# A change to a kernel

A Trainium2 kernel in raw Bass. Each change is traced through the code before it is run; then its result is given, and at the end why.

## The inputs

From the reference program:

~~~python
D_MODEL = 1024
BATCH = 1
SEQ = 256
DEPTH = 1
HEAD_DIM = 64
BRANCH_WIDTH = D_MODEL // 2
N_BRANCHES = 4
N_HEADS = BRANCH_WIDTH // HEAD_DIM
SSM_HEADS = N_HEADS
SSM_GROUPS = 2
SSM_STATE = 128
SSM_CONV = 4
SSM_CHUNK = 256
SSM_BC = SSM_GROUPS * SSM_STATE
SSM_CONV_DIM = BRANCH_WIDTH + 2 * SSM_BC
MOBA_BLOCK = 256
MOBA_TOPK = 3
MOBA_Q_CHUNK = 64
FOX_Q_BLOCK = 128
SWA_WINDOW = 128
SWA_KV_HEADS = 2
REL_BUCKETS = 32
REL_MAX_EXACT = REL_BUCKETS // 2
REL_MAX_DISTANCE = 1024
N_BIAS_HEADS = 2 * N_HEADS
D_FF = 256 * math.ceil(8 * D_MODEL / 3 / 256)
NORM_EPS = 1e-6
SPLIT_SIZES = (
    BRANCH_WIDTH,
    SSM_CONV_DIM,
    SSM_HEADS,
    3 * BRANCH_WIDTH,
    3 * BRANCH_WIDTH,
    N_HEADS,
    BRANCH_WIDTH,
    2 * SWA_KV_HEADS * HEAD_DIM,
    N_BRANCHES * D_MODEL,
)
D_IN_PROJ = sum(SPLIT_SIZES)
SPLIT_POINTS = [int(v) for v in np.cumsum(SPLIT_SIZES)[:-1]]
CHUNK = 64
Q_BLOCK = 128
N_MIX_HEADS = D_MODEL // HEAD_DIM
RWKV_DECAY_LORA = 64
def setup_inputs(seed=0):
    out = dict(first_inputs(seed))
    for name, value in second_inputs(seed + 1).items():
        if name != "x":
            out[name + "_2"] = value
    return out
def setup_inputs(seed=0):
    import zlib
    import numpy as np
    out = dict(_drawn_inputs(seed))
    spreads = {}
    factors = {'conv_b': 3.3,
     'sinks': 2.795,
     'rwkv_w2_2': 6.622,
     'rwkv_a0_2': 4.159,
     'rwkv_k_k_2': 118.866,
     'rwkv_k_a_2': 3.15,
     'rwkv_gn_g_2': 15.496,
     'rwkv_gn_b_2': 39.949,
     'mla_q_norm_g_2': 8.0,
     'mla_kv_norm_g_2': 8.0,
     'mla_q_qk_g_2': 8.0,
     'mla_k_qk_g_2': 8.0,
     'gdn_o_norm_g_2': 13.124,
     'ln_ffn_g_2': 3.564,
     'rwkv_r_k_2': 4.069}
    for name, (base, spread) in spreads.items():
        noise = np.random.default_rng([zlib.crc32(name.encode()), seed]).standard_normal(out[name].shape)
        drawn = base * np.exp(spread * noise) if base else spread * noise
        out[name] = jnp.asarray(drawn.astype(out[name].dtype))
    for name, factor in factors.items():
        out[name] = (out[name] * factor).astype(out[name].dtype)
    return out
~~~

## The kernel

This version passes the check below. Parts that the changes do not touch are left out, as marked.

~~~python
from contextlib import ExitStack
import concourse.bass as bass
from concourse import mybir
F32 = mybir.dt.float32
F32R = mybir.dt.float32r
I32 = mybir.dt.int32
ALU = mybir.AluOpType
ACT = mybir.ActivationFunctionType
AX_X = mybir.AxisListType.X
P = 128
S = 256
TT = S // P
D = 1024
KD = D // P
HD = 64
NH = 8
BW = 512
# ... lines 18 to 24 left out
MH, QK, NOPE, ROPE = 4, 96, 64, 32
# ... lines 26 to 41 left out
JOBS = [("in1", i, j) for i in range(11) for j in range(2)]
# ... lines 43 to 49 left out
JOB_AT = {j: k for k, j in enumerate(JOBS)}
SPLIT_IN2 = 3
SPLIT = ("in1", "branch", "out1", "ffn1", "down1", "out2", "ffn2", "down2")
PIECE = 2048
PIECES = [(n, i, j) for n, i, w in CHUNKS if n in SPLIT or (n == "in2" and i < SPLIT_IN2)
          for j in range(-(-w // PIECE))]
_first = PIECES.index(("out2", 0, 0))
PIECES[_first:_first + 4] = [("out2", i, j) for j in range(2) for i in range(2)]
# ... lines 58 to 64 stand in the diff
           ("q_norm", 2), ("kv_norm", 1), ("g_conv", 36), ("g_alog", 1), ("g_dtb", 1), ("o_norm", 1),
           ("q_qk", 96), ("k_qk", 96), ("w2a2", 384), ("g2", 384), ("uq", 768), ("ukv", 512),
           ("inv_freq", 16), ("strict", 128), ("incl", 128), ("levels", LEVELS * 128), ("blockones", 128), ("pair_rows", 384)]
CONSTS = [("ident", 128), ("causal", 256), ("ssd_mask", 384), ("mla_mask", 256), ("ones", 256)]
# ... lines 69 to 74 left out
    return out, at
PCOL, NP1 = columns(PARAMS)
# ... lines 77 to 83 stand in the diff
def weight_slots(kind, index):
    k = CHUNK_AT[kind, index]
# ... lines 86 to 91 left out
def ring(names, banks, start=0):
    return [(name, banks[(start + k) % len(banks)]) for k, name in enumerate(names)]
HIGH = [4, 5, 6, 7]
# ... lines 95 to 101 stand in the diff
FILLS += ring([("mla_ss",), ("lora", 0), ("lora", 1), ("lora", 2), ("lora", 3), ("rw_g", 0), ("rw_g", 1),
               ("mla_q", 0), ("mla_q", 1), ("mla_kv", 0), ("mla_kv", 1), ("kk_ss",)]
# ... lines 104 to 137 left out
def build(nc, x, weights, params, params2, consts, tables, rel_bias, norm_final, positions, table_dram, out):
    with ExitStack() as ctx:
        def sb(name, shape, dt=F32):
            return ctx.enter_context(nc.sbuf_tensor(name, shape, dt))
        sems = {}
        def sem(name):
            if name not in sems:
                sems[name] = ctx.enter_context(nc.semaphore(name))
            return sems[name]
# ... lines 147 to 150 left out
        def over(name, place, at, shape):
            return nc.alloc_sbuf_tensor_at(name, [P] + shape, F32R, offset=places[place] + 4 * at)
# ... lines 153 to 155 left out
        HN = placed("HN", [P, TT, D])
        HT = placed("HT", [P, KD, S])
        PRM = sb("PRM", [P, NP1])
        CST = sb("CST", [P, NC])
        NF = sb("NF", [P, D])
# ... lines 161 to 163 left out
        STAT = sb("STAT", [P, 64])
        SM8 = placed("SM8", [P, 1792])
        DECAY_PARTS = over("DECAY_PARTS", "SM8", 1280, [512])
# ... lines 167 to 170 left out
        ARENA = placed("ARENA", [P, 26112])
# ... lines 172 to 176 left out
        W_LOW = [[over(f"W_LOW{b}{i}", "ARENA", at, [PIECE]) for i, at in enumerate(ats)]
                 for b, ats in enumerate(((12288, 24064), (4096, 6144), (6912, 8960)))]
        HID1_HIGH, HID1_LOW = over("HID1_HIGH", "ARENA", 0, [FF1_KT, S]), over("HID1_LOW", "ARENA", 16384, [FF1_KT, S])
        HID2_HIGH, HID2_LOW = over("HID2_HIGH", "ARENA", 8192, [FF2_KT, S]), over("HID2_LOW", "ARENA", 16384, [FF2_KT, S])
        OUT2_PARTS = [(over(f"OUT2_HIGH{i}", "ARENA", a, [PIECE]), over(f"OUT2_LOW{i}", "ARENA", b, [PIECE]))
# ... lines 182 to 187 stand in the diff
            n = 1
            for v in shape:
                n *= v
            a = ARENA[:, at:at + n]
            if len(shape) == 2:
                a = a.rearrange("p (a b) -> p a b", a=shape[0])
            return a
        def prm(name, j=0, n=1):
            a = PCOL[name][0] + j
            return PRM[:, a:a + n]
# ... lines 198 to 204 left out
        def cst(name):
            a, b = CCOL[name]
            return CST[:, a:b]
# ... lines 208 to 211 left out
        ident = cst("ident")
# ... lines 213 to 216 left out
        XBC = area(8192, 8, S)
        CQ1, CK1 = area(10240, 4, S), area(11264, 4, S)
# ... lines 219 to 225 stand in the diff
        CB = area(20992, 2, 384)
        XDT = area(21760, TT, BW)
        SB_, PB_, PT_ = area(22784, 2, 384), area(23552, 2, 384), area(24320, 2, 384)
        YT_HIGH = [over(f"YT_HIGH{i}", "ARENA", at, [4, S]) for i, at in enumerate((8192, 9216))]
        YT_LOW = [over(f"YT_LOW{i}", "ARENA", at, [4, S]) for i, at in enumerate((16384, 22016))]
# ... lines 231 to 266 left out
        VM = area(19008, TT, MH * HD)
        SQQ = area(19520, 8, QK)
        QTm, KTm = area(20288, MH, S), area(21312, MH, S)
        COS, SIN, ROT = area(22336, TT, 16), area(22368, TT, 16), area(19520, 4, 128)
        YM = NF[:, 0:512].rearrange("p (t w) -> p t w", t=TT)
        YT2 = HT
        HF2 = area(24576, 2, 512)
        BK = [ctx.enter_context(nc.psum_tensor(f"bank{i}", [P, 512], F32)) for i in range(8)]
# ... lines 275 to 278 left out
        def fill_arrived(eng, name):
            eng.wait_ge(sem("fills_written"), FILL_AT[name] + 1)
            return bank_of(name)
        def fill_out(ins, name):
            ins.then_inc(sem(f"fill_out{FILLS[FILL_AT[name]][1]}"), 1)
        def wait_fill_out(eng, name):
            f = FILL_AT[name]
            eng.wait_ge(sem(f"fill_out{FILLS[f][1]}"), FILL_USES[f] + 1)
        def job_arrived(eng, job):
            eng.wait_ge(sem("jobs_written"), JOB_AT[job] + 1)
            return job_bank(job)
        def job_out(ins, job):
            ins.then_inc(sem(f"job_out{JOB_AT[job] % 4}"), 1)
        def wait_job_out(eng, job):
            j = JOB_AT[job]
            eng.wait_ge(sem(f"job_out{j % 4}"), j // 4 + 1)
# ... lines 295 to 315 left out
        def wait_piece_used(eng, k):
            kind, i, j = PIECES[k]
            if (kind, i) in TOKEN_CHUNKS and j == 0:
                eng.wait_ge(sem("first_halves"), TOKEN_CHUNKS.index((kind, i)) + 1)
            elif kind in ("ffn1", "ffn2", "in1", "in2"):
                eng.wait_ge(sem("jobs_written"), JOB_AT[kind, i, j] + 1)
            elif kind == "branch":
                eng.wait_ge(sem("jobs_written"), JOB_AT[kind, i, 2 * j + 1] + 1)
            elif kind in ("out1", "out2"):
                eng.wait_ge(sem("jobs_written"), JOB_AT[kind, i, 1] + 1)
# ... lines 326 to 335 left out
        def wait_gate_piece_used(eng, p):
            i, j = GATE_PIECES[p]
            if j == 3:
                eng.wait_ge(sem("jobs_written"), JOB_AT["gate", i, 1] + 1)
            else:
# ... lines 341 to 346 stand in the diff
        @block.sync
        def _(sp):
            for k, (kind, i, width) in enumerate(CHUNKS):
                if k >= NRING:
                    was, n = CHUNKS[k - NRING][0:2]
                    if (was, n, 0) in PIECE_AT:
                        sp.wait_ge(sem("pieces_split"), max(PIECE_AT[p] for p in PIECES if p[:2] == (was, n)) + 1)
                    else:
                        sp.wait_ge(sem("jobs_written"), max(JOB_AT[j] for j in JOBS if j[:2] == (was, n)) + 1)
# ... lines 356 to 382 left out
        NEGM, RSUM, RREC, ESINK = [STAT[:, 8 + 4 * i:12 + 4 * i].rearrange("p (u t) -> p u t", u=2) for i in range(4)]
# ... lines 384 to 394 left out
        def _(pe):
# ... lines 396 to 402 left out
            def open_fill(name):
                f = state["fill"]
                assert FILLS[f][0] == name, (FILLS[f], name)
                b = FILLS[f][1]
                if FILL_USES[f]:
                    pe.wait_ge(sem(f"fill_out{b}"), FILL_USES[f])
                return BK[b]
# ... lines 410 to 544 left out
            def row_of(h, n, sign):
                a = ident if sign > 0 else negident[:, :]
# ... lines 547 to 608 stand in the diff
                w = gate_parts(p)[0:2]
                for tt in range(TT):
                    if j == 0:
                        o = open_job(("gate", i, tt))
                        state["job"] += (1 if tt == 0 else -1)
                    else:
                        o = job_bank(("gate", i, tt))
                    ins = product3(o[:, :], [[part[:, k, tt * P:(tt + 1) * P] for k in (2 * j, 2 * j + 1)] for part in first],
                                   [[part[:, k, :] for k in range(2)] for part in w], first=(j == 0), last=(j == 3))
                    if j == 3:
                        close_job(ins)
                if j < 3:
                    ins.then_inc(sem("gate_pieces_read"), 1)
            for i in range(3, 10):
                wait_job_out(pe, ("in1", i, 0))
                wait_job_out(pe, ("in1", i, 1))
# ... lines 625 to 654 stand in the diff
                        o = open_job(("branch", i, 2 * dc + tt))
# ... lines 656 to 665 stand in the diff
                for b in range(4):
                    f = FILL_AT[fills, b]
                    pe.wait_ge(sem(f"fill_out{FILLS[f][1]}"), FILL_USES[f])
# ... lines 669 to 802 left out
            filler(0)
            for b in range(4):
# ... lines 805 to 811 stand in the diff
                if u > NU:
                    values(u - 1)
# ... lines 814 to 817 left out
                    if last:
                        close_fill(ins)
# ... lines 820 to 826 stand in the diff
            o = open_fill(("g_ss",))
            row_sums(o[:, 0:P], GSQ[0])
            close_fill(row_sums(o[:, P:2 * P], GSQ[1]))
# ... lines 830 to 849 left out
            for spots in head_pairs("by_b"):
                for o, n, m, c, h in spots:
                    pb, t = place(h)
                    pe.matmul(o[:, n * S:n * S + P], A3[pb:pb + HD, t, c * P:(c + 1) * P],
                              R3[pb:pb + HD, t, c * P:(c + 1) * P], start=True, stop=True)
                for q in range(2):
                    for o, n, m, c, h in spots:
                        pb, t = place(h)
# ... lines 858 to 871 left out
            for spots in head_pairs("by_k"):
                for o, n, m, c, h in spots:
                    pb, t = place(h)
# ... lines 875 to 901 left out
            def outputs(names, parts, state_q, state):
                for o, t, last in tile_slots(names):
                    for c in range(2):
                        for n, (a, b) in enumerate(parts):
                            for h in (2 * t, 2 * t + 1):
                                pb = HD * (h % 2)
# ... lines 908 to 915 left out
            def carried(name, keys):
                banks = open_halves((name, 0), (name, 1))
                for h in range(RH):
                    pb, t = place(h)
# ... lines 920 to 923 left out
            def inner_products(gs):
                banks = open_halves(("gqk", gs[0]), ("gqk", gs[1]))
                for n in range(2):
                    for o, g in zip(banks, gs):
                        m, c, h = PLACES[2 * g + n]
                        pb, t = place(h)
# ... lines 930 to 943 left out
            def rwkv_between(lv):
# ... lines 945 to 959 left out
                else:
# ... lines 961 to 967 left out
                    for spots in head_pairs("gkk"):
                        for q in range(2):
                            for o, n, m, c, h in spots:
                                pb, t = place(h)
# ... lines 972 to 977 left out
            def delta_between(lv):
                if lv == 1:
                    wait_fill_out(pe, ("sa", 0))
                    o = open_fill(("st",))
                    for h in range(RH):
                        pb, t = place(h)
# ... lines 984 to 1099 left out
            for h in range(RH):
                pb, t = place(h)
# ... lines 1102 to 1151 left out
        def _(act):
# ... lines 1153 to 1192 left out
            def scale_second(m):
                act.wait_ge(sem("token_scales"), 2 * TOKEN_NORMS[m] + 2)
                src, scale = (HN, TWO_SCALES[:, 1, 1:2]) if m == 2 else (X, RSTD[:, 1:2])
                act.activation(HN[:, 1, 512:D], src[:, 1, 512:D], ACT.Copy, scale=scale).then_inc(sem("hn1_second"), 1)
            def split_high(k):
                if k >= len(PIECES):
                    return
                kind, i, _ = PIECES[k]
                slot, turn = weight_slots(kind, i)
                act.wait_ge(sem(f"weights_in{slot}"), 16 * turn)
                if PIECES[k] == ("in2", 0, 0):
                    act.wait_ge(sem("hidden_split"), FF1_CHUNKS)
                elif PIECES[k] == ("in2", 0, 1):
                    fill_arrived(act, ("down1", 3))
                elif PIECES[k][0:2] in (("down1", 5), ("down2", 7)):
                    wait_piece_used(act, k - (3 if PIECES[k] in OWN_PARTS else 2))
                elif k >= 2 and kind != "out2":
                    wait_piece_used(act, k - 2)
                act.activation(piece_parts(k)[0], piece_source(k), ACT.Copy).then_inc(sem("pieces_high"), 1)
# ... lines 1212 to 1229 left out
            def gate_high(p):
                if p >= len(GATE_PIECES):
                    return
                slot, turn = weight_slots("gate", GATE_PIECES[p][0])
                act.wait_ge(sem(f"weights_in{slot}"), 16 * turn)
                if p >= 2:
                    wait_gate_piece_used(act, p - 2)
                high, _, src = gate_parts(p)
                act.activation(high, src, ACT.Copy).then_inc(sem("gate_high"), 1)
            def conv_tap(n, release=True):
# ... lines 1240 to 1252 left out
                if half and release:
                    act.wait_ge(sem("conv_tap"), n + 1)
                    act.sem_inc(sem(f"job_out{JOB_AT[job] % 4}"), 1)
# ... lines 1256 to 1270 left out
            def flat(t):
                return t.rearrange("p a b -> p (a b)")
# ... lines 1273 to 1293 left out
            act.activation(EALOG[0:NH, :], prm("a_log")[0:NH, :], ACT.Exp).then_inc(sem("a_ready"), 1)
# ... lines 1295 to 1310 left out
            def exps(u):
                br, h = ALL_UNITS[u]
# ... lines 1313 to 1322 stand in the diff
                    return
                if br == 3:
                    act.activation(ESINK[:, u % 2, :], NEGM[:, u % 2, :], ACT.Exp, bias=prm("sinks", h))
                for tt, (c0, c1) in enumerate(((0, P), (P, 384))):
                    ins = act.activation(p[:, c0:c1], s[:, c0:c1], ACT.Exp, bias=NEGM[:, u % 2, tt:tt + 1],
                                         scale=-1.0, accum_out=RSUM[:, u % 2, tt:tt + 1])
                ins.then_inc(sem("probs_ready"), 1)
            def take_probs_T(u):
                if ALL_UNITS[u][0] == 0:
# ... lines 1332 to 1382 stand in the diff
                    .then_inc(sem("operand_high"), 1)
            out1 = PIECE_AT["out1", 0, 0]
# ... lines 1385 to 1446 left out
            act.activation(levels[HD:P, 0:5, 0:HD], levels[HD:P, 0:5, HD:P], ACT.Copy).then_inc(sem("selectors_by_act"), 1)
# ... lines 1448 to 1639 left out
        def _(dve):
            steps = [0]
            def link(ins):
                steps[0] += 1
                ins.then_inc(sem("dve_steps"), 1)
                dve.wait_ge(sem("dve_steps"), steps[0])
            def bc(ap, shape):
                return ap.to_broadcast(shape)
            def flat(t):
                return t.rearrange("p a b -> p (a b)")
            def token_scale(m, tt):
# ... lines 1651 to 1672 left out
                dve.tensor_scalar(HN[:, tt, 0:n], src[:, tt, 0:n], scale, None, ALU.mult).then_inc(sem(f"hn{tt}_ready"), 1)
# ... lines 1674 to 1770 left out
            dve.tensor_scalar(DECAY, SPX[:, 0:S], EALOG[0:NH, :], -1.0, ALU.mult, ALU.mult).then_inc(sem("dt_ready"), 1)
# ... lines 1772 to 1799 left out
            def gate_low(p):
                if p >= len(GATE_PIECES):
                    return
                dve.wait_ge(sem("gate_high"), p + 1)
                high, low, src = gate_parts(p)
                dve.tensor_tensor(low, src, high.bitcast(F32), ALU.subtract).then_inc(sem("gate_split"), 1)
# ... lines 1806 to 1811 left out
            def bias_scores(u):
                br, h = ALL_UNITS[u]
                dve.wait_ge(sem("scores_written"), u + 1)
                if u >= 2:
                    dve.wait_ge(sem("probs_ready"), u - 1)
                o, s = BK[4 + u % 2], SB_[:, u % 2, :]
# ... lines 1818 to 1882 stand in the diff
                    job = ("branch", i, j)
                    if tt and (i, dc) != (3, 1):
                        split_low(PIECE_AT["branch", i, dc] + 2)
# ... lines 1886 to 1889 left out
                    if n >= 2:
                        dve.wait_ge(sem("mixed_by_pool"), n - 1)
# ... lines 1892 to 1898 stand in the diff
                operand_high_arrived()
                fill_out(dve.tensor_tensor(flat(OVER_HN[:, 2 * b:2 * b + 2, :]), bank_of(("mix_T", b))[:, :],
                                           flat(OVER_HT[:, 2 * b:2 * b + 2, :]).bitcast(F32), ALU.subtract), ("mix_T", b))
# ... lines 1902 to 1926 left out
            for c in range(FF1_CHUNKS):
# ... lines 1928 to 1938 left out
                dve.sem_inc(sem(f"job_out{JOB_AT['ffn1', c, 1] % 4}"), 1)
# ... lines 1940 to 1945 left out
            for b in range(4):
# ... lines 1947 to 1951 left out
                dve.tensor_tensor(HN[:, tt, cols], X[:, tt, cols], NF[:, cols], ALU.mult).then_inc(sem("x_gained"), 1)
# ... lines 1953 to 2025 left out
            dve.tensor_tensor(E3[:, :, :], GM[:, :, :], LW[:, :, :], ALU.subtract).then_inc(sem("decay_sums"), 1)
# ... lines 2027 to 2044 left out
            dve.tensor_scalar(QKSS, QKSS, 1.0 / QK, EPS, ALU.mult, ALU.add).then_inc(sem("qk_means"), 1)
# ... lines 2046 to 2247 left out
            def delta_between(lv):
# ... lines 2249 to 2267 left out
                elif lv == 4:
                    wait_fill_out(dve, ("gn_ss",))
                    dve.reciprocal(NROWS, NROWS).then_inc(sem("norm_rows"), 1)
# ... lines 2271 to 2296 left out
            dve.reciprocal(GROWS, GROWS).then_inc(sem("norm_rows"), 1)
# ... lines 2298 to 2325 left out
            dve.reciprocal(KROWS, KROWS).then_inc(sem("norm_rows"), 1)
# ... lines 2327 to 2330 left out
            for name, tiles in ((("o_r", 0), (0, 1)), (("o_r", 1), (2,))):
# ... lines 2332 to 2338 left out
                dve.sem_inc(sem(f"fill_out{FILLS[FILL_AT[name]][1]}"), 1)
            last_low(2)
            wait_piece_used(dve, PIECE_AT["out2", 1, 0])
# ... lines 2342 to 2360 left out
        def _(pool):
# ... lines 2362 to 2370 left out
            pool.dma_start(table_dram, PT_[0:2 * NH, 0, :].unsqueeze(1).to_broadcast([2 * NH, P, 384])).then_inc(sem("table_stored"), 16)
            pool.wait_ge(sem("table_stored"), 16)
            def load_bias(n):
                row, heads, at, used = BIAS_LOADS[n]
                if used:
                    pool.wait_ge(sem("scores_read"), used)
                diagonal = bass.AP(tensor=table_dram.tensor, offset=table_dram.offset + row * P * 384 + P - 1,
                                   ap=[[383, P], [P * 384, heads], [1, S]])
                pool.dma_start(HEAD_BIAS[:, at:at + heads, :], diagonal).then_inc(sem(f"bias_in{n}"), 16)
            load_bias(0)
            wait_fill_out(pool, ("cb", 0))
            wait_fill_out(pool, ("cb", 1))
# ... lines 2383 to 2393 stand in the diff
                    n = 4 * i + j - 4
                    wait_job_out(pool, ("branch", i, j))
                    mix = HN[:, tt, dc * 512:(dc + 1) * 512]
# ... lines 2397 to 2493 left out
        "gate": lambda i: k_tiles(splits["gate"][:, i * 512:(i + 1) * 512]),
        "branch": lambda i: k_tiles(a["w_branch"][0, i]),
# ... lines 2496 to 2549 left out
    after = np.where(key >= t, 0.0, NEG)
# ... lines 2551 to 2570 left out
~~~

## The check

Each version is built for the chip and then run in the instruction-level simulator with its race detector on. The run must end, and the outputs must be finite and agree with the reference within bounds. A version can fail by a data race, a semaphore race, a deadlock, NaN or inf, wrong values, a read of memory that it has not written, or a refusal by the build. The simulator fills memory that was never written with NaN and refuses most reads of bytes that still belong to an earlier tile. The race detector takes semaphore waits and drains, with what follows from them, as order. Queue order serves between TensorE's matmuls and transposes, except in the row-tile case below; on another engine it does not order a compute instruction's write after an earlier compute instruction's read, whatever the distance. It also counts as data races, when nothing orders them, two engines on one PSUM bank and 32-partition quadrant, reads included; two matmuls from different row tiles of one tiling mode into one bank and quadrant; and two Pool instructions in which different Q7 cores both read or both write the same 16 partitions, the cores being counted from each operand's start partition. A wait on an engine's compute instruction covers its earlier compute instructions. Most reads of SBUF or PSUM bytes last written under another tensor's name are refused, padding included.

## Change 1, to the kernel above

~~~diff
--- before.py
+++ after.py
@@ -58,7 +58,7 @@
 PIECE_AT = {p: k for k, p in enumerate(PIECES)}
 GATE_PIECE = 2 * 512
 GATE_PIECES = [(i, j) for i in range(8) for j in range(4)]
-BIAS_LOADS = [(0, 8, 0, 0), (8, 4, 0, 20), (12, 4, 4, 24)]
+BIAS_LOADS = [(0, 8, 0, 0), (8, 2, 0, 20), (12, 2, 2, 20), (10, 2, 4, 24), (14, 2, 6, 24)]
 PARAMS = [("norm_mix", 8), ("norm_ffn", 8), ("ln_mix", 8), ("ln_ffn", 8), ("conv_w", 32), ("conv_b", 8),
           ("ssm_norm", 4), ("dt_bias", 1), ("a_log", 1), ("forget_bias", 1), ("sinks", 8), ("d_skip", 8)]
 PARAMS2 = [("mu", 11), ("w0", 3), ("a0", 3), ("k_k", 3), ("k_a", 3), ("r_k", 3), ("gn_g", 3), ("gn_b", 3),
@@ -77,7 +77,9 @@
 P2COL, NP2 = columns(PARAMS2)
 CCOL, NC = columns(CONSTS)
 TCOL, NT = columns(TABLES)
-UNITS = [(b, h) for b in (2, 0, 1, 3) for h in range(NH)]
+UNITS = [(b, h) for b, heads in ((2, range(NH)), (0, range(NH)), (1, range(NH)), (3, (0, 5, 1, 4, 2, 7, 3, 6)))
+         for h in heads]
+NP = len(UNITS) // 2
 TWO_PI_A, TWO_PI_B, TWO_PI_C = 6.28125, 0.0019340515136718750, 1.2556659146e-06
 ROUND = 12582912.0
 E_HALF = 0.6065306597126334
@@ -95,7 +97,7 @@
 ALL8 = [4, 5, 6, 7, 0, 1, 2, 3]
 FILLS = norm_fills(0) + [(("table",), 4)]
 FILLS += [(("dt_T",), 5), (("xs_T", 0), 6), (("xs_T", 1), 7), (("cb", 0), 4), (("cb", 1), 5)]
-FILLS += [(("y_T", i, b), 4 + 2 * (i % 2) + b) for i in range(4) for b in range(2)]
+FILLS += [(("y_T", 0, b), JOB_AT["gate", 6, b] % 4) for b in range(2)]
 FILLS += [(("mix_T", b), 4 + b) for b in range(4)]
 FILLS += norm_fills(1) + [(("down1", b), 4 + b) for b in range(4)]
 FILLS += norm_fills(2)
@@ -182,6 +184,7 @@
                       for i, (a, b) in enumerate(((3584, 5632), (7680, 22016), (15872, 17920), (19968, 22016)))]
         OWN_PARTS = {("down1", 5, 0): (over("DOWN1_HIGH", "HT", 0, [PIECE]), over("DOWN1_LOW", "ARENA", 22016, [PIECE])),
                      ("down2", 7, 1): (over("DOWN2_HIGH", "HT", 0, [PIECE]), over("DOWN2_LOW", "HN", 0, [PIECE])),
+                     ("branch", 0, 1): (over("BRANCH_HIGH", "ARENA", 14336, [PIECE]), over("BRANCH_LOW", "HT", 0, [PIECE])),
                      ("in2", 0, 0): (over("LATENT_HIGH", "ARENA", 5632, [PIECE]), over("LATENT_LOW", "ARENA", 7680, [PIECE])),
                      ("in2", 0, 1): (over("KEY_HIGH", "ARENA", 0, [1280]), over("KEY_LOW", "ARENA", 1280, [1280]))}
         def area(at, *shape):
@@ -219,7 +222,7 @@
         BQ1, BK1 = area(12288, 4, S), area(13312, 4, S)
         DQ1, DK1 = area(14336, 4, S), area(15360, S)
         CV1, BV1, DV1 = area(15616, TT, BW), area(16640, TT, BW), area(17664, TT, P)
-        YB = [HN[:, 0, :].rearrange("p (t w) -> p t w", t=TT)] + [area(17920 + 1024 * i, TT, BW) for i in range(3)]
+        YB = [HN[:, 0, :].rearrange("p (t w) -> p t w", t=TT)] + [area(17920 + 1024 * i, 4, S) for i in range(3)]
         SILZ = HN[:, 1, :].rearrange("p (t w) -> p t w", t=TT)
         HEAD_BIAS = HT
         GATE_HIGH = [over(f"GATE_HIGH{i}", "ARENA", 8192 + GATE_PIECE * i, [2, 512]) for i in range(2)]
@@ -341,6 +344,12 @@
                 eng.wait_ge(sem("gate_pieces_read"), 3 * i + j + 1)
         def attention_units(n):
             return sum(1 for b, _ in ALL_UNITS[:n] if b != 0)
+        def state_units(n):
+            return n - attention_units(n)
+        def group(u):
+            return u // 2 if u < NU else NP + u - NU
+        def probsT_bank(u):
+            return BK[4 if u == NU - 1 else 6]
         ALL_UNITS = UNITS + [(4, h) for h in range(MH)]
         NU = len(UNITS)
         block = ctx.enter_context(nc.Block())
@@ -547,62 +556,92 @@
                 return a[0:NH, h:h + 1].to_broadcast([NH, n])
             def both_parts(h, n, sign):
                 return PICK[0 if sign > 0 else 1][:, h:h + 1].to_broadcast([P, n])
-            def scores(u):
+            def operands(u):
                 br, h = ALL_UNITS[u]
-                if u >= 2:
-                    pe.wait_ge(sem("scores_read"), u - 1)
-                o = BK[4 + u % 2]
-                if br == 0:
-                    a = DECAY_PARTS[:, 0:S]
-                    for (c0, c1, s0) in ((0, S, 0), (S, 384, P)):
-                        pe.matmul(o[:, c0:c1], both_parts(h, P, 1), a[:, s0:S], start=True, stop=False)
-                        ins = pe.matmul(o[:, c0:c1], a[:, s0:s0 + P], both_parts(h, c1 - c0, -1),
-                                        start=False, stop=True)
-                    ins.then_inc(sem("scores_written"), 1)
-                    return
-                pb, t = HD * (h % 2), h // 2
                 if br == 4:
-                    q, k = QTm[0:QK, h, :], KTm[0:QK, h, :]
-                elif br == 3:
-                    pb, t = HD * (h // 4), h % 4
-                    q, k = DQ1[pb:pb + HD, t, :], DK1[pb:pb + HD, :]
-                else:
-                    Q, K = (CQ1, CK1) if br == 2 else (BQ1, BK1)
-                    q, k = Q[pb:pb + HD, t, :], K[pb:pb + HD, t, :]
+                    return QTm[0:QK, h, :], KTm[0:QK, h, :]
+                if br == 3:
+                    pb = HD * (h // 4)
+                    return DQ1[pb:pb + HD, h % 4, :], DK1[pb:pb + HD, :]
+                Q, K = (CQ1, CK1) if br == 2 else (BQ1, BK1)
+                pb = HD * (h % 2)
+                return Q[pb:pb + HD, h // 2, :], K[pb:pb + HD, h // 2, :]
+            def scores(units):
+                br = ALL_UNITS[units[0]][0]
                 for (c0, c1, q0) in ((0, P, 0), (P, 384, P)):
                     n = c1 - c0
-                    ins = pe.matmul(o[:, c0:c1], q[:, q0:q0 + P], k[:, 0:n], start=True, stop=(br != 2))
+                    for u in units:
+                        q, k = operands(u)
+                        ins = pe.matmul(BK[4 + u % 2][:, c0:c1], q[:, q0:q0 + P], k[:, 0:n], start=True, stop=(br != 2))
+                        if c0 and br != 2:
+                            ins.then_inc(sem("scores_written"), 1)
                     if br == 2:
                         cum = DECAY_PARTS[:, S:2 * S]
-                        pe.matmul(o[:, c0:c1], cum[:, q0:q0 + P], both_parts(h, n, 1), start=False, stop=False)
-                        ins = pe.matmul(o[:, c0:c1], both_parts(h, P, -1), cum[:, 0:n], start=False, stop=True)
+                        for u in units:
+                            o, h = BK[4 + u % 2], ALL_UNITS[u][1]
+                            pe.matmul(o[:, c0:c1], cum[:, q0:q0 + P], both_parts(h, n, 1), start=False, stop=False)
+                            ins = pe.matmul(o[:, c0:c1], both_parts(h, P, -1), cum[:, 0:n], start=False, stop=True)
+                            if c0:
+                                ins.then_inc(sem("scores_written"), 1)
+            def state_scores(u):
+                o, h, a = BK[4 + u % 2], ALL_UNITS[u][1], DECAY_PARTS[:, 0:S]
+                for (c0, c1, s0) in ((0, S, 0), (S, 384, P)):
+                    pe.matmul(o[:, c0:c1], both_parts(h, P, 1), a[:, s0:S], start=True, stop=False)
+                    ins = pe.matmul(o[:, c0:c1], a[:, s0:s0 + P], both_parts(h, c1 - c0, -1), start=False, stop=True)
                 ins.then_inc(sem("scores_written"), 1)
+            def pair_scores(p):
+                if p:
+                    pe.wait_ge(sem("scores_read"), 2 * p)
+                if UNITS[2 * p][0]:
+                    scores((2 * p, 2 * p + 1))
+                else:
+                    state_scores(2 * p)
+                    state_scores(2 * p + 1)
             def probs_T(u):
                 if ALL_UNITS[u][0] == 0:
                     return
-                pe.wait_ge(sem("probs_ready"), u + 1)
+                if u < NU:
+                    pe.wait_ge(sem("probs_normed"), attention_units(u + 1))
+                else:
+                    pe.wait_ge(sem("probs_ready"), u + 1)
                 n = attention_units(u)
-                if n:
+                if n and u != NU - 1:
                     pe.wait_ge(sem("probsT_by_act"), n)
                 for j in range(3):
-                    ins = pe.transpose(BK[6][:, j * P:(j + 1) * P], PB_[:, u % 2, j * P:(j + 1) * P], ident)
+                    ins = pe.transpose(probsT_bank(u)[:, j * P:(j + 1) * P], PB_[:, u % 2, j * P:(j + 1) * P], ident)
                 ins.then_inc(sem("probsT_written"), 1)
-            def values(u):
-                br, h = ALL_UNITS[u]
-                if br == 0:
-                    pe.wait_ge(sem("mix_by_pool"), u + 1 - attention_units(u + 1))
-                else:
-                    pe.wait_ge(sem("probsT_by_act"), attention_units(u + 1))
-                if u >= 1:
-                    pe.wait_ge(sem("heads_done"), u)
-                V, a = {0: (XDT, h * HD), 1: (BV1, h * HD), 2: (CV1, h * HD), 3: (DV1, (h // 4) * HD),
-                        4: (VM, h * HD)}[br]
-                o = BK[7][:, (u % 2) * P:(u % 2 + 1) * P]
+            def token_values(o, u, V, a):
                 pt = PT_[:, u % 2, :]
                 pe.matmul(o[:, 0:HD], pt[:, 0:P], V[:, 0, a:a + HD], start=True, stop=True)
                 pe.matmul(o[:, HD:2 * HD], pt[:, P:2 * P], V[:, 0, a:a + HD], start=True, stop=False)
-                pe.matmul(o[:, HD:2 * HD], pt[:, 2 * P:3 * P], V[:, 1, a:a + HD], start=False, stop=True)\
+                return pe.matmul(o[:, HD:2 * HD], pt[:, 2 * P:3 * P], V[:, 1, a:a + HD], start=False, stop=True)
+            def values(u):
+                pe.wait_ge(sem("probsT_by_act"), attention_units(u + 1))
+                pe.wait_ge(sem("heads_done"), group(u))
+                token_values(BK[7][:, (u % 2) * P:(u % 2 + 1) * P], u, VM, ALL_UNITS[u][1] * HD)\
                     .then_inc(sem("heads_written"), 1)
+            def pair_values(p):
+                br, units = UNITS[2 * p][0], (2 * p, 2 * p + 1)
+                if br == 0:
+                    pe.wait_ge(sem("mix_by_pool"), state_units(2 * p + 2))
+                else:
+                    pe.wait_ge(sem("probsT_by_act"), attention_units(2 * p + 2))
+                if p >= 2:
+                    pe.wait_ge(sem("heads_done"), p - 1)
+                o = BK[7][:, (p % 2) * S:(p % 2 + 1) * S]
+                if br == 0:
+                    for u in units:
+                        ins = token_values(o[:, (u % 2) * P:(u % 2 + 1) * P], u, XDT, UNITS[u][1] * HD)
+                    ins.then_inc(sem("heads_written"), 1)
+                    return
+                V = {1: BV1, 2: CV1, 3: DV1}[br]
+                for n, (c0, k0, k1) in enumerate(((0, 0, S), (P, S, 384))):
+                    for u in units:
+                        h = UNITS[u][1]
+                        a, pb = HD * (h // 4 if br == 3 else h), HD * (h % 2)
+                        ins = pe.matmul(o[pb:pb + HD, c0:S], V[:, n, a:a + HD], PT_[:, u % 2, k0:k1],
+                                        start=(n == 0), stop=(n == 1))
+                ins.then_inc(sem("heads_written"), 1)
             def gate_piece(p):
                 i, j = GATE_PIECES[p]
                 pe.wait_ge(sem("gate_split"), p + 1)
@@ -625,30 +664,38 @@
             for name in (("xs_T", 0), ("xs_T", 1), ("cb", 0), ("cb", 1)):
                 wait_fill_out(pe, name)
             pe.wait_ge(sem("rows_ready"), 1)
-            for u in range(NU + 1):
-                if u < NU:
-                    scores(u)
-                if u >= 1:
-                    probs_T(u - 1)
-                if u < NU:
-                    gate_piece(u)
-                if u >= 1:
-                    values(u - 1)
-            def branch_T(i):
-                if i == 0:
-                    pe.wait_ge(sem("ya_ready"), 2)
-                    pe.wait_ge(sem("heads_done"), NU)
+            def branch_T():
+                pe.wait_ge(sem("ya_ready"), 2)
+                for tt in range(TT):
+                    wait_job_out(pe, ("gate", 6, tt))
                 for b in range(2):
-                    o = open_fill(("y_T", i, b))
+                    o = open_fill(("y_T", 0, b))
                     for j in range(2):
                         for tt in range(TT):
                             k = 2 * b + j
                             ins = pe.transpose(o[:, j * S + tt * P:j * S + (tt + 1) * P],
-                                               YB[i][:, tt, k * P:(k + 1) * P], ident)
+                                               YB[0][:, tt, k * P:(k + 1) * P], ident)
                     close_fill(ins)
+            for p in range(NP):
+                pair_scores(p)
+                if p:
+                    probs_T(2 * p - 2)
+                gate_piece(2 * p)
+                if p:
+                    probs_T(2 * p - 1)
+                if p == NP - 1:
+                    branch_T()
+                gate_piece(2 * p + 1)
+                if p:
+                    pair_values(p - 1)
+            probs_T(NU - 2)
+            probs_T(NU - 1)
             def branch_product(i):
-                wait_fill_out(pe, ("y_T", i, 0))
-                wait_fill_out(pe, ("y_T", i, 1))
+                if i:
+                    pe.wait_ge(sem("y_split"), i)
+                else:
+                    wait_fill_out(pe, ("y_T", 0, 0))
+                    wait_fill_out(pe, ("y_T", 0, 1))
                 for dc in range(2):
                     w = split_piece("branch", i, dc)
                     for tt in range(TT):
@@ -656,10 +703,9 @@
                         close_job(product3(o[:, :], [[part[:, k, tt * P:(tt + 1) * P] for k in range(4)]
                                                      for part in (YT_HIGH[i % 2], YT_LOW[i % 2])],
                                            [[part[:, k, :] for k in range(4)] for part in w]))
-            branch_T(0)
+                    if i == 0 and dc == 0:
+                        pair_values(NP - 1)
             for i in range(4):
-                if i < 3:
-                    branch_T(i + 1)
                 branch_product(i)
             def down(kind, high, low, nk, ready, fills):
                 o = [bank_of((fills, b)) for b in range(4)]
@@ -805,7 +851,8 @@
                 wait_fill_out(pe, ("mla_T", b))
             for u in range(NU, NU + MH + 1):
                 if u < NU + MH:
-                    scores(u)
+                    pe.wait_ge(sem("scores_read"), u - 1)
+                    scores((u,))
                 if u > NU:
                     probs_T(u - 1)
                 filler(u - NU + 1)
@@ -820,7 +867,7 @@
             pe.wait_ge(sem("norm_rows"), 1)
             spread_rows([("kk_r", 0), ("kk_r", 1)], KROWS)
             f_job("in2", 5, 1)
-            pe.wait_ge(sem("heads_done"), NU + MH)
+            pe.wait_ge(sem("heads_done"), NP + MH)
             head_sums([("bonus", 0), ("bonus", 1)], T3, "rw_squares", 2)
             f_job("in2", 6, 0)
             pe.wait_ge(sem("gdn_squares"), 2)
@@ -1313,10 +1360,11 @@
                 act.wait_ge(sem("scores_read"), u + 1)
                 if u >= 2:
                     if ALL_UNITS[u - 2][0] == 0:
-                        act.wait_ge(sem("mix_by_pool"), u - 1 - attention_units(u - 1))
+                        act.wait_ge(sem("mix_by_pool"), state_units(u - 1))
                     else:
                         act.wait_ge(sem("probsT_written"), attention_units(u - 1))
-                    act.wait_ge(sem("heads_done"), u - 1)
+                if u >= NU + 2:
+                    act.wait_ge(sem("heads_done"), group(u) - 1)
                 s, p = SB_[:, u % 2, :], PB_[:, u % 2, :]
                 if br == 0:
                     act.activation(p, s, ACT.Exp).then_inc(sem("probs_ready"), 1)
@@ -1332,51 +1380,62 @@
                     return
                 act.wait_ge(sem("probsT_written"), attention_units(u + 1))
                 if u >= 2:
-                    act.wait_ge(sem("heads_written"), u - 1)
-                act.activation(PT_[:, u % 2, :], BK[6][:, 0:384], ACT.Copy).then_inc(sem("probsT_by_act"), 1)
+                    act.wait_ge(sem("heads_written"), group(u) if u < NU + 2 else group(u) - 1)
+                act.activation(PT_[:, u % 2, :], probsT_bank(u)[:, 0:384], ACT.Copy).then_inc(sem("probsT_by_act"), 1)
             def take_gate(i, tt):
                 o = job_arrived(act, ("gate", i, tt))
                 job_out(act.activation(GT[:, tt, i * 512:(i + 1) * 512], o[:, :], ACT.Tanh, scale=0.5), ("gate", i, tt))
             act.wait_ge(sem("table_stored"), 16)
-            for u in range(NU + 1):
-                if u < NU:
-                    exps(u)
-                if u >= 1:
-                    take_probs_T(u - 1)
-                if u == 18:
+            for p in range(NP):
+                gate_high(2 * p + 1)
+                if p:
+                    take_probs_T(2 * p - 2)
+                exps(2 * p)
+                if p >= 2:
+                    take_gate(*divmod(p - 2, 2))
+                if p:
+                    take_probs_T(2 * p - 1)
+                exps(2 * p + 1)
+                if p == 11:
                     act.wait_ge(sem("ya_gated"), 1)
                     for tt in range(TT):
                         act.activation(SQ1[:, tt, :], YB[0][:, tt, :], ACT.Square,
                                        accum_out=SUMSQ[:, tt:tt + 1]).then_inc(sem("ya_sums"), 1)
-                if u == 20:
+                if p == 13:
                     root(1, MEANSQ, RMS, "ya_means", "ya_roots")
-                if u == 26:
-                    act.wait_ge(sem("heads_done"), 24)
+                gate_high(2 * p + 2)
+                if p == 14:
+                    act.wait_ge(sem("heads_done"), 12)
                     split_high(PIECE_AT["branch", 0, 0])
-                gate_high(u + 1)
-                i, tt = divmod(u - 4, 4)
-                if u >= 4 and tt < TT:
-                    take_gate(i, tt)
+            def y_high(i):
+                if i == 0:
+                    wait_gate_piece_used(act, 30)
+                    for b in range(2):
+                        o = fill_arrived(act, ("y_T", 0, b))
+                        for j in range(2):
+                            ins = act.activation(YT_HIGH[0][:, 2 * b + j, :], o[:, j * S:(j + 1) * S], ACT.Copy,
+                                                 scale=prm("ssm_norm", 2 * b + j))
+                        ins.then_inc(sem("y_high"), 1)
+                    return
+                if i == 1:
+                    wait_gate_piece_used(act, 31)
+                else:
+                    job_arrived(act, ("branch", i - 2, 3))
+                act.wait_ge(sem("heads_done"), {1: 12, 2: 4, 3: 16}[i])
+                act.activation(flat(YT_HIGH[i % 2]), flat(YB[i]), ACT.Copy).then_inc(sem("y_high"), 1)
+            y_high(0)
+            take_probs_T(NU - 2)
+            take_probs_T(NU - 1)
+            split_high(PIECE_AT["branch", 0, 1])
+            y_high(1)
+            take_gate(7, 0)
             take_gate(7, 1)
             act.dma_start(P2[:, 0:NP2], params2).then_inc(sem("params2_in"), 16)
-            act.wait_ge(sem("heads_done"), NU)
-            def take_y_T(i):
-                for b in range(2):
-                    o = fill_arrived(act, ("y_T", i, b))
-                    if i >= 2:
-                        job_arrived(act, ("branch", i - 2, 3))
-                    for j in range(2):
-                        ins = act.activation(YT_HIGH[i % 2][:, 2 * b + j, :], o[:, j * S:(j + 1) * S], ACT.Copy,
-                                             scale=prm("ssm_norm", 2 * b + j) if i == 0 else 1.0)
-                    ins.then_inc(sem("y_high"), 1)
-            take_y_T(0)
-            split_high(PIECE_AT["branch", 0, 1])
-            take_y_T(1)
             for i in range(4):
                 split_high(PIECE_AT["branch", i, 0] + 2)
                 split_high(PIECE_AT["branch", i, 0] + 3)
                 if i < 2:
-                    take_y_T(i + 2)
+                    y_high(i + 2)
             for b in range(4):
                 o = fill_arrived(act, ("mix_T", b))
                 act.activation(flat(OVER_HT[:, 2 * b:2 * b + 2, :]), o[:, :], ACT.Copy)\
@@ -1818,65 +1877,95 @@
                 if br == 0:
                     dve.tensor_tensor(s, o[:, 0:384], cst("ssd_mask"), ALU.add).then_inc(sem("scores_read"), 1)
                     return
-                m = {1: HEAD_BIAS[:, h, :], 2: cst("causal"), 3: HEAD_BIAS[:, h, :], 4: cst("mla_mask")}[br]
+                m = {1: HEAD_BIAS[:, h, :], 2: cst("causal"), 3: HEAD_BIAS[:, (0, 1, 4, 5, 2, 3, 6, 7).index(h), :],
+                     4: cst("mla_mask")}[br]
                 init = NSINK[:, h:h + 1] if br == 3 else 3e38
                 dve.tensor_tensor_reduce(s[:, 0:P], o[:, 0:P], m[:, P:S], -1.0, init, ALU.add, ALU.min,
                                          NEGM[:, u % 2, 0:1])
                 dve.tensor_tensor_reduce(s[:, P:384], o[:, P:384], m, -1.0, init, ALU.add, ALU.min,
                                          NEGM[:, u % 2, 1:2]).then_inc(sem("scores_read"), 1)
-            def finish_head(u):
-                br, h = ALL_UNITS[u]
-                dve.wait_ge(sem("heads_written"), u + 1)
-                o = BK[7][:, (u % 2) * P:(u % 2 + 1) * P].rearrange("p (t w) -> p t w", t=TT)
-                y = (YM if br == 4 else YB[br])[:, :, h * HD:(h + 1) * HD]
+            def normalise(u):
+                br, h = UNITS[u]
                 if br == 0:
-                    dve.tensor_tensor(y, o, y, ALU.add).then_inc(sem("heads_done"), 1)
                     return
+                dve.wait_ge(sem("probs_ready"), u + 1)
                 if br == 3:
                     link(dve.tensor_tensor(RSUM[:, u % 2, :], RSUM[:, u % 2, :], ESINK[:, u % 2, :], ALU.add))
                 link(dve.reciprocal(RREC[:, u % 2, :], RSUM[:, u % 2, :]))
-                dve.tensor_tensor(y, o, bc(RREC[:, u % 2, :].unsqueeze(2), [P, TT, HD]), ALU.mult)\
+                for tt, (c0, c1) in enumerate(((0, P), (P, 384))):
+                    ins = dve.tensor_scalar(PB_[:, u % 2, c0:c1], PB_[:, u % 2, c0:c1], RREC[:, u % 2, tt:tt + 1], None,
+                                            ALU.mult)
+                ins.then_inc(sem("probs_normed"), 1)
+            def finish_pair(p):
+                dve.wait_ge(sem("heads_written"), p + 1)
+                o = BK[7][:, (p % 2) * S:(p % 2 + 1) * S]
+                for u in (2 * p, 2 * p + 1):
+                    br, h = UNITS[u]
+                    pb = HD * (h % 2)
+                    if br == 0:
+                        y = YB[0][:, :, h * HD:(h + 1) * HD]
+                        ins = dve.tensor_tensor(y, o[:, (u % 2) * P:(u % 2 + 1) * P].rearrange("p (t w) -> p t w", t=TT), y,
+                                                ALU.add)
+                    elif br == 3:
+                        ins = dve.tensor_copy(YB[br][pb:pb + HD, h // 2, :], o[pb:pb + HD, :])
+                    elif u % 2:
+                        ins = dve.tensor_copy(YB[br][:, h // 2, :], o)
+                ins.then_inc(sem("heads_done"), 1)
+            def finish_head(u):
+                h = ALL_UNITS[u][1]
+                dve.wait_ge(sem("heads_written"), group(u) + 1)
+                o = BK[7][:, (u % 2) * P:(u % 2 + 1) * P].rearrange("p (t w) -> p t w", t=TT)
+                link(dve.reciprocal(RREC[:, u % 2, :], RSUM[:, u % 2, :]))
+                dve.tensor_tensor(YM[:, :, h * HD:(h + 1) * HD], o, bc(RREC[:, u % 2, :].unsqueeze(2), [P, TT, HD]), ALU.mult)\
                     .then_inc(sem("heads_done"), 1)
-            def normalise_ssd(u):
-                if u == 17:
-                    dve.wait_ge(sem("heads_done"), 16)
+            def normalise_ssd(p):
+                if p == 10:
+                    dve.wait_ge(sem("heads_done"), 8)
                     dve.scalar_tensor_tensor(out=flat(YB[0]), in0=flat(YB[0]), scalar=0.5, in1=flat(SILZ), op0=ALU.mult,
                                              op1=ALU.mult).then_inc(sem("ya_gated"), 1)
-                elif u == 19:
+                elif p == 12:
                     dve.wait_ge(sem("ya_sums"), 2)
                     dve.tensor_scalar(MEANSQ, SUMSQ, 1.0 / BW, EPS, ALU.mult, ALU.add).then_inc(sem("ya_means"), 1)
-                elif u == 21:
+                elif p == 14:
                     dve.wait_ge(sem("ya_roots"), 1)
                     link(dve.reciprocal(RSTD, RMS))
                     for tt in range(TT):
                         dve.tensor_scalar(YB[0][:, tt, :], YB[0][:, tt, :], RSTD[:, tt:tt + 1], None, ALU.mult)\
                             .then_inc(sem("ya_ready"), 1)
-            for u in range(NU + 1):
-                if u in (16, 24, 28):
-                    dve.wait_ge(sem(f"bias_in{(16, 24, 28).index(u)}"), 16)
-                if u < NU:
-                    bias_scores(u)
-                gate_low(u + 1)
-                if u >= 1:
-                    finish_head(u - 1)
-                if u >= 17:
-                    normalise_ssd(u)
-                if u == 27:
+            for p in range(NP):
+                for n in {8: (0,), 12: (1, 2), 14: (3, 4)}.get(p, ()):
+                    dve.wait_ge(sem(f"bias_in{n}"), 16)
+                bias_scores(2 * p)
+                bias_scores(2 * p + 1)
+                gate_low(2 * p + 1)
+                if p >= 2:
+                    finish_pair(p - 2)
+                normalise(2 * p)
+                normalise_ssd(p)
+                normalise(2 * p + 1)
+                gate_low(2 * p + 2)
+                if p == 14:
                     split_low(PIECE_AT["branch", 0, 0])
-            def take_y_T(i):
-                for b in range(2):
-                    o = fill_arrived(dve, ("y_T", i, b))
-                    dve.wait_ge(sem("y_high"), 2 * i + b + 1)
-                    for j in range(2):
-                        k = 2 * b + j
-                        ins = dve.scalar_tensor_tensor(out=YT_LOW[i % 2][:, k, :], in0=o[:, j * S:(j + 1) * S],
-                                                       scalar=prm("ssm_norm", k) if i == 0 else 1.0,
-                                                       in1=YT_HIGH[i % 2][:, k, :].bitcast(F32),
-                                                       op0=ALU.mult, op1=ALU.subtract)
-                    fill_out(ins, ("y_T", i, b))
-            take_y_T(0)
+            def y_low(i):
+                if i == 0:
+                    for b in range(2):
+                        o = fill_arrived(dve, ("y_T", 0, b))
+                        dve.wait_ge(sem("y_high"), b + 1)
+                        for j in range(2):
+                            k = 2 * b + j
+                            ins = dve.scalar_tensor_tensor(out=YT_LOW[0][:, k, :], in0=o[:, j * S:(j + 1) * S],
+                                                           scalar=prm("ssm_norm", k), in1=YT_HIGH[0][:, k, :].bitcast(F32),
+                                                           op0=ALU.mult, op1=ALU.subtract)
+                        fill_out(ins, ("y_T", 0, b))
+                    return
+                dve.wait_ge(sem("y_high"), i + 2)
+                dve.tensor_tensor(flat(YT_LOW[i % 2]), flat(YB[i]), flat(YT_HIGH[i % 2]).bitcast(F32), ALU.subtract)\
+                    .then_inc(sem("y_split"), 1)
+            y_low(0)
+            finish_pair(NP - 2)
             split_low(PIECE_AT["branch", 0, 1])
-            take_y_T(1)
+            finish_pair(NP - 1)
+            y_low(1)
             for i in range(4):
                 for j in range(4):
                     dc, tt = divmod(j, 2)
@@ -1892,7 +1981,7 @@
                     job_out(dve.scalar_tensor_tensor(out=TMP[:, n % 2, :] if i else mix, in0=g, scalar=1.0,
                                                      in1=o[:, :], op0=ALU.add, op1=ALU.mult), job)
                 if i < 2:
-                    take_y_T(i + 2)
+                    y_low(i + 2)
             split_low(PIECE_AT["out1", 0, 1])
             fill_arrived(dve, ("mix_T", 3))
             for b in range(4):
@@ -2383,11 +2472,11 @@
             for u, (br, h) in enumerate(UNITS):
                 if br == 0:
                     pool.wait_ge(sem("probs_ready"), u + 1)
-                    pool.wait_ge(sem("heads_written"), u - 1)
+                    pool.wait_ge(sem("heads_written"), group(u))
                     pool.tensor_tensor(PT_[:, u % 2, :], PB_[:, u % 2, :], CB[:, h // 4, :], ALU.mult)\
                         .then_inc(sem("mix_by_pool"), 1)
-            load_bias(1)
-            load_bias(2)
+            for n in range(1, 5):
+                load_bias(n)
             for i in range(1, 4):
                 for j in range(4):
                     dc, tt = divmod(j, 2)
~~~

### Trace

1. Hunks in order.
- `BIAS_LOADS`: five loads, two heads each after the first.
- `UNITS`: branch 3 order (0,5,1,4,2,7,3,6); `NP = len(UNITS) // 2` = 16.
- `FILLS`: only `("y_T",0,b)` remain, in bank `JOB_AT["gate",6,b] % 4`.
- `OWN_PARTS`: piece ("branch",0,1) gets `BRANCH_HIGH` (ARENA 14336) and `BRANCH_LOW` (HT).
- `YB[1..3]` become [4, S].
- Helpers `state_units`, `group`, `probsT_bank` (BK4 for u=31, else BK6).
- TensorE: paired scores, `probs_T` on `probs_normed`, `pair_values` into halves of BK7, `branch_T` inside p=15, `y_split`.
- ScalarE: pair loop, `y_high`.
- VectorE: `normalise`, `finish_pair`, `y_low`.
- Pool: `heads_written` wait by `group`, four later bias loads.

2. Row tiles in `scores`. The pair has pb 0 and 64 (branch 3: h//4 is 0,1 for (0,5), (1,4), (2,7), (3,6)) and writes `BK[4 + u % 2]`, so two banks. `scores_read >= 2p` frees both. No shared bank.

3. Bias slots. `(0,1,4,5,2,3,6,7).index(h)`: heads 0,1 take slots 0,1 (row 8), heads 4,5 slots 2,3 (row 12), heads 2,3 slots 4,5 (row 10), heads 6,7 slots 6,7 (row 14). Units 16..19 read slots 0..3, covered by `used` 20; units 20..23 read 4..7, covered by 24. VectorE waits `bias_in1,2` at p=12 and `bias_in3,4` at p=14, matching the heads used.

4. `HT` against `BRANCH_LOW`. `split_low(branch,0,1)` follows `finish_pair(14)`, whose wait `heads_written >= 15` follows `probsT_by_act >= 22`. It also follows `y_low(0)`, which waits `y_high`, issued by ScalarE after `exps(31)` waited `scores_read >= 32`. The last bias read is ordered.

5. `PB_` reuse. `exps(u)` waits `probsT_written >= attention_units(u-1)`, the transpose of u-2, which waited `probs_normed` for u-2. That also covers the VectorE reads of `RSUM`, `ESINK` and `RREC` of that slot. `NEGM`: `bias_scores(u)` waits `probs_ready >= u-1`. In `normalise`, `link` orders `RREC` before use. `RREC` overwrite at u+2 follows `probs_ready >= u+3`, which follows `probs_normed` of u. At the state gap, `exps(8)` and `exps(9)` wait transposes of 6 and 7, so units 16, 17 are covered transitively.

6. Issue order, p=0..2, for a cycle. TensorE p=1: `pair_scores(1)` needs `scores_read 2`; `probs_T(0)` needs `normalise(0)`, which needs `exps(0)`; `gate_piece(2)` needs `gate_low(2)` at end of VectorE p=0; `probs_T(1)` needs `probsT_by_act 1`, given by `take_probs_T(0)` at ScalarE p=1, preceded by `gate_high(3)` that needs gate piece 1 used (TensorE p=0). `take_probs_T(2)` waits `heads_written >= 1`, from `pair_values(0)` ending TensorE p=1. `take_gate(0,0)` at p=2 follows piece 3 in TensorE p=1. `gate_high(2p+2)` waits piece 2p. No cycle.

7. BK7. `pair_values(p)` writes `BK[7][:, (p % 2) * S:(p % 2 + 1) * S]` after `heads_done >= p - 1`, meaning `finish_pair(p-2)` is complete. `finish_pair(p-1)` reads the other half of the same bank, and different columns of one bank and quadrant still collide, as the Trainium skill page "PSUM — Partial Sum Buffer" states. Are `finish_pair(p-1)` and `pair_values(p)` ordered?

8. First trip: `finish_pair(0)` against `pair_values(1)`. VectorE p=2 issues `bias_scores(4)`, `(5)`, `gate_low(5)`, `finish_pair(0)`, `normalise(4)`, `normalise(5)`, `gate_low(6)`. TensorE p=2 issues scores(4,5), `probs_T(2)`, `gate_piece(4)`, `probs_T(3)`, `gate_piece(5)`, `pair_values(1)`. The waits before `pair_values(1)`:
- `gate_split >= 6`: incremented by `gate_low(5)`, issued before `finish_pair(0)`.
- `probs_normed >= 4`: `normalise(3)`, VectorE p=1.
- `probsT_by_act >= 4`: `take_probs_T(3)` at ScalarE p=2, preceded by `exps(4)` (`scores_read >= 5`, `bias_scores(4)`), `take_gate(0,0)`, `probsT_written >= 4`, `heads_written >= 1`. The old `heads_done` wait in `exps` is now behind `if u >= NU + 2`.
- `heads_done >= p - 1`: guarded by `p >= 2`; with p=1 no wait exists.
None follows `finish_pair(0)`.

9. The opposite order? `finish_pair(0)` waits only `heads_written >= 1` (`pair_values(0)`), and earlier VectorE waits reach `scores_written 6` and `gate_high 6`. `gate_high(5)` waits gate piece 3 used, TensorE p=1. All precede `pair_values(1)` on TensorE. So the two are unordered both ways.

10. Footprints. `finish_pair(0)`, branch 2, u=1: `dve.tensor_copy(YB[br][:, h // 2, :], o)` reads BK7 columns 0:256 on all 128 partitions. `pair_values(1)` writes columns 256:512 on partitions 0:64 (h=2) and 64:128 (h=3). Same bank, all four quadrants, VectorE read with TensorE write. The check counts this as a data race. The old code waited `heads_done >= u`, the immediately previous unit; the new wait reaches back two pairs. Middle trip p=9: wait `heads_done >= 8` covers `finish_pair(7)`, while `finish_pair(8)` again sits after `gate_low(21)` and is open. It recurs each trip.

11. Does anything stop the run earlier? Build: matmul output at partition 64 with M=64, N=256 or 128, within one bank; `start=True` for each head clears separate quadrants. `finish_pair` always binds `ins` by the odd unit. VectorE operands take one PSUM input. `open_fill(("y_T",0,0))` asserts fill order: it follows `cb` and precedes `mix_T`. The `FILL_USES` and `fill_out` counts for banks 0..3 lie in lines left out.

12. Later places. Tail: `probs_T(31)` writes BK4 after `probs_normed 24`, which follows `bias_scores(30)`. `y_high(0)` needs piece 30 and the fill at p=15; `branch_T` needs `ya_ready 2` (VectorE p=14) and `take_gate(6,0)`, `(6,1)` at ScalarE p=14 and 15, neither waiting on later TensorE work. `pair_values(15)` sits after `split_piece(branch,0,0)` and before piece (0,1); `split_high(branch,0,1)` precedes `y_high(1)`, whose `heads_done 12` is met. `y_high(3)` waits 16. `BRANCH_HIGH` at 14336..16384 covers DQ1, DK1 and part of CV1, all finished by then. `y_low(i)` waits `y_high >= i+2`: 2 increments from i=0, then one each, consistent. Pool `heads_written >= group(8) = 4` covers `pair_values(3)` reading `PT_`.

13. Weighing. No build refusal or cycle is shown by the printed lines. The unordered pair on BK7, `finish_pair(0)` against `pair_values(1)`, holds on every schedule and arises at p=2, before any tail question. The run is forecast to stop there with a PSUM bank data race.

Verdict before the run: it fails with a data race (chance of passing: 7 in 100).

### Result

The version failed with a data race.

~~~text
PsumBankConflict: PSUM bank conflict (core 0): PE WRITE(bank7) and the earlier DVE READ(bank7) both use PSUM bank 7, partitions 0-31, and nothing orders them: the earlier instruction is DVE instruction #145 and engine PE is only synchronized with DVE instructions through #144.
Prior Instruction I-8936 : DVE TensorCopy wait:S[heads_written]>=1 out=[dt.float32@ARENA_set+18944:[[26112, 128], [1, 256]]] in=[dt.float32@bank7_set:[[512, 128], [1, 256]]]  update:S[heads_done]++1
Current Instruction I-1416 :  PE Matmult wait:S[probsT_by_act]>=4 out=[dt.float32@bank7_set+256:[[512, 64], [1, 256]]] in=[dt.float32@ARENA_set+24320:[[26112, 128], [1, 256]], dt.float32@ARENA_set+15744:[[26112, 128], [1, 64]]] start_tensor_calc=True stop_tensor_calc=False tile_size=(128, 64) tile_position=(0, 0) 
~~~

## Trying a fix

Steps 7 to 10 already found this. DVE instruction #145 is `finish_pair(0)` reading BK7 columns 0:256; the PE Matmult at `bank7_set+256`, waiting `probsT_by_act` for 4, is `pair_values(1)`. A repair must make each pair wait for the immediately previous copy.

~~~diff
--- before.py
+++ after.py
@@ -627,6 +627,6 @@
                 else:
                     pe.wait_ge(sem("probsT_by_act"), attention_units(2 * p + 2))
-                if p >= 2:
-                    pe.wait_ge(sem("heads_done"), p - 1)
+                if p:
+                    pe.wait_ge(sem("heads_done"), p)
                 o = BK[7][:, (p % 2) * S:(p % 2 + 1) * S]
                 if br == 0:
~~~

`heads_done >= p` puts `finish_pair(p - 1)` before `pair_values(p)`, and `heads_written` orders the way back, so BK7 has one user at a time. No cycle: VectorE at trip p+1 reaches that copy needing only the scores of the trip and `pair_values(p - 1)`. At the tail `finish_pair(14)` needs only `y_T` fills issued at p=15. The risk is a hidden fault in the `y_T` banks, `BRANCH_HIGH` or left-out lines; the printed waits there hold, so a pass is likelier. Chance of passing: 72 in 100.

The patched version passed the check.

The run confirms the patch in the simulator; the patched version was not run on a chip. It cures the race and gives up the overlap of `finish_pair(p - 1)` with `pair_values(p)`, so the two halves no longer buy anything. Both uses of "needing only" are too narrow: the copy also follows `gate_low(2p+3)`, which waits `gate_high`, and `finish_pair(14)` waits `heads_written >= 15`. The "must" before the patch is too strong: putting the two halves in different banks would also remove this fault, if a bank were free. No other place needs mending in the printed lines.

## Why change 1 failed

The deciding rule comes from the check: two engines on one bank and quadrant race, whatever the columns. The Trainium skill page "PSUM — Partial Sum Buffer" agrees, with `PSUM_COLLISION` and mostly wrong data for readers. A chip would be harmed whenever the two overlap in time (not run). Before the change, `values` protected its two regions of `BK[7]` by `pe.wait_ge(sem("heads_done"), u)`.

The trace in hindsight. The forecast was right, and steps 8 to 10 decided it. Step 10 also holds at p=9: `pair_values(9)` waits `probsT_by_act >= 12`. That needs `take_probs_T(19)`, which ScalarE issues at p=10 after `exps(20)`, so this wait reaches `bias_scores(20)` but not `finish_pair(8)`. Step 12 left "all finished by then" unargued: ScalarE issues `take_probs_T(31)` before `split_high(branch,0,1)`, and its wait `probsT_written >= 24` covers the earlier TensorE reads of `DQ1`, `DK1` and `CV1`. Step 11 left the `FILL_USES` counts open, as they lie in left-out lines. The failing run settles the build doubt, and the patched version settles the tail and cycle doubts in the simulator only.

To carry over. When a change double-buffers inside one PSUM bank and loosens the writer's wait to two trips back, check that each TensorE write is ordered after the previous trip's read of that bank and quadrant. The read must likewise be ordered after the write that it consumes, and the same holds for any two engines, two readers included. Separate columns give no protection; buffers in different banks, or in different 32-partition quadrants, need no such wait between them.
